# A change to a kernel

A Trainium2 kernel in Tile. Each change is traced through the code before it is run; then its result is given, and at the end why.

## The inputs

From the reference program:

~~~python
D_MODEL = 1024
BATCH = 1
SEQ = 256
DEPTH = 1
DEC_BATCH = 1
DEC_SEQ = 2048
PAST_LEN = 512
GRID_W = 64
MIX_W = D_MODEL
GROUP_W = MIX_W // 4
N_IN_BLOCKS = 10
D_FF = 4 * D_MODEL
EPS = 1e-6
F_MIN = 1e-30
ADA_CHUNKS = 6
CONV_K = 31
CONV_PAD = CONV_K // 2
GM_CHUNK = 128
GM_HEADS = 4
GM_HD = GROUP_W // GM_HEADS
HG_HEADS = 4
HG_DK = GROUP_W // HG_HEADS
HG_CHUNK = 64
S5_IN = 16
S5_GROUPS = GROUP_W // S5_IN
S5_P = 64
POS_BASE = 10000.0
kernel_name = 'hybrid_diffusion_ctx_prefix_step'
_first_inputs = setup_inputs
_narrow_inputs = setup_inputs
~~~

The reference program's inputs, by name, type and shape:

~~~text
x_prompt: float32 [1, 256, 1024]
x_sample: float32 [1, 2048, 1024]
state_hgrn: float32 [1, 1, 2, 4, 64, 64]
state_s5_re: float32 [1, 1, 2, 16, 64]
state_s5_im: float32 [1, 1, 2, 16, 64]
c: float32 [1, 1024]
c_ctx: float32 [1024]
norm1_g: float32 [1, 1024]
norm2_g: float32 [1, 1024]
ada_w: float32 [1, 1024, 6144]
ada_b: float32 [1, 6144]
w_in: float32 [1, 1024, 2560]
conv_w: float32 [1, 31, 256]
conv_b: float32 [1, 256]
conv_ln_g: float32 [1, 256]
conv_ln_b: float32 [1, 256]
gmlp_norm_g: float32 [1, 256]
gmlp_ws: float32 [1, 4, 128, 128]
gmlp_bs: float32 [1, 4, 128]
hgrn_lb_logits: float32 [2, 1, 256]
hgrn_norm_g: float32 [1, 256]
s5_a_re: float32 [1, 2, 16, 64]
s5_a_im: float32 [1, 2, 16, 64]
s5_log_dt: float32 [1, 2, 16]
s5_b_re: float32 [1, 2, 16, 64, 16]
s5_b_im: float32 [1, 2, 16, 64, 16]
s5_c_re: float32 [1, 2, 16, 16, 64]
s5_c_im: float32 [1, 2, 16, 16, 64]
s5_d: float32 [1, 256]
s5_glu_w: float32 [1, 256, 256]
s5_glu_b: float32 [1, 256]
w_out: float32 [1, 1024, 1024]
mlp_w1: float32 [1, 1024, 4096]
mlp_w2: float32 [1, 4096, 1024]
final_norm_g: float32 [1024]
~~~

## The kernel

This version passes the check below. Parts that the changes do not touch are left out, as marked.

~~~python
import math
from contextlib import ExitStack
import numpy as np
import concourse.bass as bass
import concourse.tile as tile
from concourse import mybir
from concourse._compat import with_exitstack
F32 = mybir.dt.float32
F32R = mybir.dt.float32r
I32 = mybir.dt.int32
AF = mybir.ActivationFunctionType
ALU = mybir.AluOpType
AX = mybir.AxisListType
PSUM = bass.MemoryType.PSUM
DRAM = bass.MemoryType.DRAM
D_MODEL = 1024
GW = 256
GRID_W = 64
EPS = 1e-6
F_MIN = 1e-30
CONV_K = 31
PAD = 15
HEADS = 4
DK = 64
S5G = 16
S5L = 8
CTX = 256
LAT = 2048
TOK = CTX + LAT
JC = CTX // S5L
JL = LAT // S5L
J = JC + JL
CH = 128
NCH = TOK // CH
TWO_PI = 2.0 * math.pi
BLOCKS = [(0, 256, 0)] + [(256 + 512 * i, 512, 1) for i in range(4)]
DEFER = (1, 3)
AHEAD = 2
X0 = 3132
ROT = ((0, 1, 2, 3), (0, 1))
P1_ORDER = [1, 2, 3, 4, 0]
class Carve:
    def __init__(self, tile_):
        self.t, self.end, self.tags, self.n = tile_, 0, {}, {}
    def tile(self, shape, dt, tag, name, bufs=1):
        size = int(np.prod(shape[1:]))
        if tag not in self.tags:
            self.tags[tag] = (self.end, size)
            self.end += size * bufs
        at, most = self.tags[tag]
        i = self.n[tag] = (self.n.get(tag, -1) + 1) % bufs
        assert size <= most and self.end <= self.t.shape[1]
        v = self.t[:, at + i * most:at + i * most + size]
        if len(shape) > 2:
            v = v.rearrange("p (a b) -> p a b", a=shape[1])
        return v
@with_exitstack
def trunk_kernel(ctx, tc, I, O):
    nc = tc.nc
    V, A, G, PE, SP = nc.vector, nc.scalar, nc.gpsimd, nc.tensor, nc.sync
    dram = ctx.enter_context(tc.tile_pool(name="dram", bufs=1, space=DRAM))
    cst = ctx.enter_context(tc.tile_pool(name="cst", bufs=1))
    wts = ctx.enter_context(tc.tile_pool(name="wts", bufs=1))
    act = ctx.enter_context(tc.tile_pool(name="act", bufs=1))
    psums = {}
    uid = [0]
    def nm(s):
        uid[0] += 1
        return f"{s}_{uid[0]}"
    def pg():
        return psums["g"].tile([128, 512], F32, tag="pg", name=nm("pg"))
    def pa():
        return psums["a"].tile([128, 512], F32, tag="pa", name=nm("pa"))
    def pb():
        return psums["b"].tile([128, 512], F32, tag="pb", name=nm("pb"))
    def pdd():
        return psums["d"].tile([128, 512], F32, tag="pd", name=nm("pd"))
    def psc():
        return psums["s"].tile([128, 1024], F32, tag="ps", name=nm("psc"))
    def f32(ap):
        return ap.bitcast(F32)
    def const(name, shape, src, dt=F32, pool=None, q=None):
        t = (pool or cst).tile(shape, dt, tag=name, name=name)
        (q or SP).dma_start(t, src)
        return t
    s5p = cst.tile([128, 3, 16], F32, tag="s5p", name="s5p")
# ... lines 87 to 92 left out
    ident = const("ident", [128, 128], I["ident"], q=A)
    ones = cst.tile([128, 128], F32, tag="ones", name="ones")
    V.memset(ones, 1.0)
    hones = cst.tile([128, 128], F32, tag="hones", name="hones")
# ... lines 97 to 99 left out
    hind = cst.tile([128, 2], F32, tag="hind", name="hind")
    V.tensor_copy(hind, hones[:, 0:128:64])
    epsb = cst.tile([128, 1], F32, tag="epsb", name="epsb")
    V.memset(epsb, EPS)
    lb = cst.tile([128, 4], F32, tag="lb", name="lb")
    omlb = cst.tile([128, 4], F32, tag="omlb", name="omlb")
    lbt = cst.tile([128, 4], F32, tag="lbt", name="lbt")
    def lower_bounds():
        V.tensor_tensor(lb, lbl, lbl, ALU.subtract)
        A.activation(lb, lb, AF.Exp)
        V.reciprocal(lbt, lb)
        V.tensor_tensor(lb, lb, lbt, ALU.mult)
        V.tensor_tensor(lb, lb, lb, ALU.subtract)
        V.tensor_scalar(omlb, lb, -1.0, 1.0, ALU.mult, ALU.add)
    nlo = [0]
    def wtile():
        return wts.tile([128, 2, 1024], F32R, tag="whl", name=nm("whl"), bufs=4)
    def split_unit(raw, pool_only, w=1024, every=3, t=None):
        t = t or wtile()
        hi, lo = t[:, 0, :], t[:, 1, :]
        A.activation(hi[:, :w], raw[:, :w], AF.Copy)
        nlo[0] += 1
        if pool_only or nlo[0] % every == 0:
            for h_ in (slice(0, 512), slice(512, w)):
                G.tensor_tensor(lo[:, h_], raw[:, h_], f32(hi[:, h_]), ALU.subtract)
        else:
            V.tensor_tensor(lo[:, :w], raw[:, :w], f32(hi[:, :w]), ALU.subtract)
        return hi, lo
    def load_unit(src, pool_only=True, every=3):
        raw = wts.tile([128, 1024], F32, tag="wraw", name=nm("wraw"), bufs=3)
        SP.dma_start(raw, src)
        return split_unit(raw, pool_only, every=every)
    kept = {}
    def kept_unit(name, i, pool_only=True, every=3, keep=True):
        t = wtile()
        if (name, i) in kept:
            SP.dma_start(f32(t), f32(kept[name, i]))
            return t[:, 0, :], t[:, 1, :]
        raw = wts.tile([128, 1024], F32, tag="wraw", name=nm("wraw"), bufs=3)
        SP.dma_start(raw, I[name][i])
        split_unit(raw, pool_only, every=every, t=t)
        kept[name, i] = dt_(f"{name}_hl{i}", [128, 2, 1024], F32R)
        SP.dma_start(f32(kept[name, i]), f32(t))
        return t[:, 0, :], t[:, 1, :]
    def gemm_cm(ps, n, unit, hs, ts=None):
        ts = ts or slice(0, n)
        hi, lo = unit
        for k in range(8):
            wh, wl = hi[:, k * 128:(k + 1) * 128], lo[:, k * 128:(k + 1) * 128]
            xh, xl = hs[k]
            PE.matmul(ps[:, :n], wh, xh[:, ts], start=k == 0, stop=False)
            PE.matmul(ps[:, :n], wh, xl[:, ts], start=False, stop=False)
            PE.matmul(ps[:, :n], wl, xh[:, ts], start=False, stop=k == 7)
    csil = cst.tile([128, 8, 2], F32, tag="csil", name="csil")
    A.activation(csil, cond, AF.Sigmoid)
    V.tensor_tensor(csil, csil, cond, ALU.mult)
    adaT = cst.tile([128, 48, 2], F32, tag="adaT", name="adaT")
    gs1 = cst.tile([128, 2, 8], F32, tag="gs1", name="gs1")
    gs2 = cst.tile([128, 2, 8], F32, tag="gs2", name="gs2")
    def dt_(name, shape, dt=F32):
        return dram.tile(shape, dt, tag=name, name=name)
    NB = len(BLOCKS)
    hD = [dt_(f"hD{b}", [2, 128, 8, BLOCKS[b][1]], F32R) for b in range(NB)]
    mixD = [dt_(f"mixD{b}", [128, 8, BLOCKS[b][1]]) for b in range(NB)]
    qD = [dt_(f"qD{b}", [128, 4, BLOCKS[b][1]]) for b in range(NB)]
# ... lines 165 to 172 left out
    def xblock(pool, b, bufs=1, w=None, halves=1, engs=None, pos=False):
        t0, n, _ = BLOCKS[b]
        x8 = pool.tile([128, 8, w or n], F32, tag="x8", name=nm("x8"), bufs=bufs)
# ... lines 176 to 192 left out
    def rms_rstd(pool, x8, n, eng=None, ps=None, cols=False):
        acc = None
        for k in range(8):
            sq = pool.tile([128, x8.shape[2]], F32, tag="sq", name=nm("sq"), bufs=2)
# ... lines 197 to 201 left out
        ps = ps or pa()
# ... lines 203 to 206 left out
    def rstd_sums(sq, n, ps, heads=1):
        ind = hind if heads > 1 else ones[:, 0:1]
        for i in range(n // 128):
            PE.matmul(ps[:, i * heads:(i + 1) * heads], sq[:, i * 128:(i + 1) * 128], ind, start=True, stop=True)
    def rstd_rows(n, scale, ps, heads=1, in_place=False, sums=None):
        m = n // 128
        r = act.tile([128, 8], F32, tag="rcol", name=nm("rcol"), bufs=2)[:, :m * heads]
# ... lines 214 to 222 left out
        rstd = act.tile([128, 512], F32, tag="rstd", name=nm("rstd"), bufs=2)
        A.activation(rstd[:, :n], ps[:, :n], AF.Copy)
        return rstd
    def rstd_cols(sq, n, scale, ps, heads=1, in_place=False):
        rstd_sums(sq, n, ps, heads=heads)
        return rstd_rows(n, scale, ps, heads, in_place)
    def rstd_of(ps, n, scale, in_place=False):
        A.activation(ps[:, :n], ps[:, :n], AF.Sqrt, bias=epsb, scale=scale)
        rstd = ps if in_place else act.tile([128, 512], F32, tag="rstd", name=nm("rstd"), bufs=2)
        V.reciprocal(rstd[:, :n], ps[:, :n])
        return rstd
    def hl(pool, w=512):
        hi = pool.tile([128, w], F32R, tag="hi", name=nm("hi"))
        lo = pool.tile([128, w], F32R, tag="lo", name=nm("lo"))
        return hi, lo
    def modulate1(pool, hpool, x8, n, rstd, gain, shift, k, w=512, t=None):
        if t is None:
            t = pool.tile([128, w], F32, tag="hm", name=nm("hm"), bufs=2)
        V.scalar_tensor_tensor(t[:, :n], x8[:, k, :n], gain[:, k:k + 1], rstd[:, :n], ALU.mult, ALU.mult)
        hi, lo = hl(hpool, w)
        A.activation(hi[:, :n], t[:, :n], AF.Identity, bias=shift[:, k:k + 1])
        V.scalar_tensor_tensor(lo[:, :n], t[:, :n], shift[:, k:k + 1], f32(hi[:, :n]), ALU.add, ALU.subtract)
        return hi, lo
    def modulate(pool, hpool, x8, n, rstd, gain, shift, w=512, hms=None):
        return [modulate1(pool, hpool, x8, n, rstd, gain, shift, k, w, hms and hms[k % 2]) for k in range(8)]
    rt8 = cst.tile([128, 16], F32, tag="rt8", name="rt8")
    def s5_pack(pk):
        cut = lambda o, k: pk[:, 16 * o:16 * o + 16 * k]
        pw = {q: (cut(2 + i, 1), cut(3 + i, 1)) for i, q in ((0, 1), (2, 2), (4, 4))}
        pb = [cut(8 + 16 * i, 16).rearrange("p (g n) -> p g n", g=16) for i in range(2)]
        pc = [cut(40 + 16 * i, 16).rearrange("p (g n) -> p g n", g=16) for i in range(2)]
        return cut(0, 1), cut(1, 1), pw, pb, pc
    def cmul(eng, o, a, b, tmp):
        eng.tensor_tensor(o[0], a[0], b[0], ALU.mult)
        eng.tensor_tensor(tmp, a[1], b[1], ALU.mult)
        eng.tensor_tensor(o[0], o[0], tmp, ALU.subtract)
        eng.tensor_tensor(o[1], a[0], b[1], ALU.mult)
        eng.tensor_tensor(tmp, a[1], b[0], ALU.mult)
        eng.tensor_tensor(o[1], o[1], tmp, ALU.add)
    def s5_small(sp):
        def sm(tag, shape=(128, 16)):
            return sp.tile(list(shape), F32, tag=tag, name=nm(tag))
# ... lines 265 to 267 left out
        def tt(o, a, b, op):
            V.tensor_tensor(o, a, b, op)
# ... lines 270 to 288 left out
        MAGIC = 12582912.0
# ... lines 290 to 292 left out
        def reduce_angle(r, th, kk):
            V.tensor_scalar(kk, th, 1.0 / TWO_PI, MAGIC, ALU.mult, ALU.add)
            V.tensor_scalar(kk, kk, MAGIC, None, ALU.subtract)
            V.scalar_tensor_tensor(r, kk, -C1, th, ALU.mult, ALU.add)
            V.scalar_tensor_tensor(r, kk, -C2, r, ALU.mult, ALU.add)
            V.scalar_tensor_tensor(r, kk, -C3, r, ALU.mult, ALU.add)
            V.tensor_scalar(r, r, 3.1415925, -3.1415925, ALU.min, ALU.max)
        def sincos(si, co, cm1, r):
            A.activation(si, r, AF.Sin)
            A.activation(cm1, r, AF.Sin, scale=0.5)
            V.scalar_tensor_tensor(cm1, cm1, -2.0, cm1, ALU.mult, ALU.mult)
            V.tensor_scalar(co, cm1, 1.0, None, ALU.add)
# ... lines 305 to 330 left out
        def csq(o, a):
            tt(o[0], a[0], a[0], ALU.mult)
            tt(t1, a[1], a[1], ALU.mult)
            tt(o[0], o[0], t1, ALU.subtract)
            V.scalar_tensor_tensor(o[1], a[0], 2.0, a[1], ALU.mult, ALU.mult)
# ... lines 336 to 342 left out
        for t_, off, one in ((pb, 0, (u8r.unsqueeze(2), u8i.unsqueeze(2))),
                             (pc, 1, (pb[0][:, :, 15:16], pb[1][:, :, 15:16]))):
# ... lines 345 to 355 left out
    def s5_tables(sp, scr, small):
        def sm(tag, shape=(128, 16)):
            return sp.tile(list(shape), F32, tag=tag, name=nm(tag))
# ... lines 359 to 383 left out
        def cm(o, a, br, bi, g_, n):
            t = [sm(x, (128, 512))[:, :2 * g_ * n].rearrange("p (r g n) -> p r g n", r=2, n=n) for x in ("tA", "tB")]
            for t_, b_ in zip(t, (br, bi)):
                V.tensor_tensor(t_, a, b_.unsqueeze(1).unsqueeze(3).to_broadcast([128, 2, g_, n]), ALU.mult)
            V.tensor_tensor(o[:, 0], t[0][:, 0], t[1][:, 1], ALU.subtract)
            V.tensor_tensor(o[:, 1], t[0][:, 1], t[1][:, 0], ALU.add)
        for q in range(4):
# ... lines 391 to 403 left out
            for ri in range(2):
# ... lines 405 to 407 left out
                ps = psums["t" if q < 2 else "u"].tile([128, 512], F32, tag="pt", name=nm("pt"))
# ... lines 409 to 426 left out
            ps = psums["t" if q < 2 else "u"].tile([128, 512], F32, tag="pt", name=nm("pt"))
# ... lines 428 to 438 left out
    def s5_kernels():
        for s in range(8):
            SP.dma_start(tabD[:, 16 * s:16 * s + 16, 0:128].rearrange("g c f -> c g f"),
                         kdD[:, :, 7 - s:15 - s, :].rearrange("c g d o -> c g (d o)"))
    def ada_late(ap_):
        c32 = cond32(ap_)
        for q in range(16):
            aws = []
            for r in range(2):
                aw = ap_.tile([128, 4, 256], F32, tag="awt", name=nm("awt"), bufs=2)
# ... lines 449 to 455 left out
    tot = cst.tile([128, 4, NCH], F32, tag="tot", name="tot")
    def pass1_save(b, hs):
        n = BLOCKS[b][1]
        if b != P1_ORDER[-1]:
            for k in range(8):
                SP.dma_start(f32(hD[b][0, :, k, :]), f32(hs[k][0][:, :n]))
                SP.dma_start(f32(hD[b][1, :, k, :]), f32(hs[k][1][:, :n]))
    def pass1_h(b, xp, hp, pre):
        t0, n, c = BLOCKS[b]
        x8, rstd = pre
        hs = modulate(xp, hp, x8, n, rstd, gs1[:, c, :], adaT[:, 0:8, c])
        pass1_save(b, hs)
        return hs
    def pass1_x(b, xp):
        x8 = xblock(xp, b, w=512, halves=4)
        return x8, rms_rstd(xp, x8, BLOCKS[b][1], V)
    def gemm_tm(ps, w, xs, wh, wl, first, last):
        xh, xl = xs
        PE.matmul(ps[:, :w], xh, wh, start=first, stop=False)
        PE.matmul(ps[:, :w], xl, wh, start=False, stop=False)
        PE.matmul(ps[:, :w], xh, wl, start=False, stop=last)
    def t_out(b, i, ps, vt, p1):
        A.activation(vt[:, i, :], ps[:, 0:256], AF.Copy)
        st = p1.tile([128, 256], F32, tag="st", name=nm("st"), bufs=2)
        A.activation(st, ps[:, 256:512], AF.Copy)
        r0 = BLOCKS[b][0] + i * 128
        dst = s5uD[0][r0:r0 + 128, :] if b == 0 else s5uD[1][r0 - CTX:r0 - CTX + 128, :]
        SP.dma_start(dst, st)
    def vt_tile(p1):
        return p1.tile([128, 4, 256], F32, tag="vt", name=nm("vt"), bufs=2)
    def q_out(b, ps, p1):
        n = BLOCKS[b][1]
        qn = p1.tile([128, 512], F32, tag="qn", name=nm("qn"))
        A.activation(qn[:, :n], ps[:, :n], AF.Sigmoid)
        V.tensor_tensor(qn[:, :n], ps[:, :n], qn[:, :n], ALU.mult)
        return qn
    def f_tile(p1):
        return p1.tile([128, 1024], F32, tag="f", name=nm("f"), bufs=2)
    def f_out(b, h, ps, f):
        n = BLOCKS[b][1]
        v = f[:, (h % 2) * n:(h % 2 + 1) * n]
        A.activation(v, ps[:, :n], AF.Sigmoid)
        A.activation(v, v, AF.Identity, bias=lb[:, h:h + 1], scale=omlb[:, h:h + 1])
    def pass1_t(b, hs, p1):
        us = [kept_unit("w_p1t", i) for i in range(4)]
        vt = vt_tile(p1)
        for i in range(BLOCKS[b][1] // CH):
            ps = pg()
            for k in range(8):
                wh, wl = (x[:, (k % 2) * 512:(k % 2) * 512 + 512] for x in us[k // 2])
                gemm_tm(ps, 512, [x[:, i * 128:(i + 1) * 128] for x in hs[k]], wh, wl, k == 0, k == 7)
            t_out(b, i, ps, vt, p1)
        return vt
    def pass1_g(b, pair, hs, p1):
        n = BLOCKS[b][1]
        ps = pg()
        gemm_cm(ps, n, kept_unit("w_p1c", 3 * pair), hs)
        qn = q_out(b, ps, p1)
        f = f_tile(p1)
        for hh in range(2):
            ps = pg()
            gemm_cm(ps, n, kept_unit("w_p1c", 3 * pair + 1 + hh), hs)
            f_out(b, 2 * pair + hh, ps, f)
        return qn, f
    def cond32(rpool):
        c32 = rpool.tile([128, 8, 32], F32, tag="c32", name=nm("c32"))
        G.memset(c32, 0.0)
        G.tensor_copy(c32[:, :, 0:2], csil)
        return c32
    def ada_unit(pt, aws, c32, rpool, blocks):
        for r in range(2):
            for j in range(4):
                PE.matmul(pt[32 * j:32 * j + 32, 0:256], c32[:, 4 * r + j, :], aws[r][:, j, :],
                          start=r == 0, stop=r == 1)
        row = rpool.tile([128, 256], F32, tag="row", name=nm("row"))
        A.activation(row, pt[:, 0:256], AF.Copy)
        for j in range(2):
            PE.matmul(pt[:, 256 + 2 * j:258 + 2 * j], row[:, j * 128:(j + 1) * 128], sel, start=True, stop=True)
        V.tensor_tensor(adaT[:, blocks, :], pt[:, 256:260].rearrange("p (j c) -> p j c", j=2),
                        adab[:, blocks].unsqueeze(2).to_broadcast([128, 2, 2]), ALU.add)
    def first_block(b, adap, xp, hp, p1):
# ... lines 537 to 539 left out
        def load(k):
            aw = adap.tile([128, 8, 256], F32, tag="aw", name=nm("aw"), bufs=2)
            SP.dma_start(aw, I["ada_w0"][k])
            raw = wts.tile([128, 1024], F32, tag="wraw", name=nm("wraw"), bufs=3)
            SP.dma_start(raw[:, 0:512], I["w_p1t"][k // 2][:, (k % 2) * 512:(k % 2) * 512 + 512])
            SP.dma_start(raw[:, 512:w].rearrange("p (u f) -> p u f", u=2),
                         I["w_p1c"][0:2, :, k * 128:(k + 1) * 128].rearrange("u p f -> p u f"))
            return aw, raw
# ... lines 548 to 551 left out
        ps = pg()
        for k in range(0, 8, 2):
            sq = [xp.tile([128, 512], F32, tag=tag, name=nm("sq"), bufs=2) for tag in ("sq", "hm")]
# ... lines 555 to 561 left out
        hs, ws_ = [], []
        def ready(k):
            aw, raw = loads[k]
            ada_unit(pa(), (aw[:, 0:4], aw[:, 4:8]), c32, adap, slice(k, k + 9, 8))
            V.scalar_tensor_tensor(gs1[:, :, k], adaT[:, 8 + k, :], 1.0, n1g[:, k:k + 1].to_broadcast([128, 2]),
                                   ALU.add, ALU.mult)
            hs.append(modulate1(xp, hp, x8, n, rstd, gs1[:, c, :], adaT[:, 0:8, c], k))
            ws_.append(split_unit(raw, True, w))
        ready(0)
        for k in range(8):
# ... lines 572 to 574 left out
            if k == 0:
                pts = [psums["w"].tile([128, 512], F32, tag="pw", name=nm("pw")) for _ in range(m - 1)] + [pg()]
# ... lines 577 to 580 left out
            for i in range(2):
                ws = slice(512 + 128 * i, 640 + 128 * i)
                PE.matmul(pcs[i][:, :n], hi[:, ws], hs[k][0][:, :n], start=k == 0, stop=False)
                PE.matmul(pcs[i][:, :n], hi[:, ws], hs[k][1][:, :n], start=False, stop=False)
                PE.matmul(pcs[i][:, :n], lo[:, ws], hs[k][0][:, :n], start=False, stop=k == 7)
            if k + 4 < 8:
                loads.append(load(k + 4))
        state0.append((b, pts, pcs, hs, p1))
    state0 = []
    def first_out():
        b, pts, pcs, hs, p1 = state0[0]
        m, n = len(pts), BLOCKS[b][1]
        pass1_save(b, hs)
        vt = vt_tile(p1)
        qn = q_out(b, pcs[0], p1)
        f = f_tile(p1)
        f_out(b, 0, pcs[1], f)
        for i in (m - 1,) + tuple(range(m - 1)):
            t_out(b, i, pts[i], vt, p1)
        ps = pg()
        gemm_cm(ps, n, kept_unit("w_p1c", 2), hs)
        f_out(b, 1, ps, f)
        first.extend((hs, vt, (qn, f)))
    first = []
    def hgrn_local(b, pair, qn, f, vt, p1, qz, Sx, masks_):
        t0, n, c = BLOCKS[b]
        n2 = 2 * n
        m = n // CH
        m2 = 2 * m
        c0 = t0 // CH
        def w(tag):
            return p1.tile([128, 1024], F32, tag=tag, name=nm(tag), bufs=2)
        kt, q, at = w("kt"), w("q"), w("at")
        f = f[:, :n2]
        for hh in range(2):
            for d in range(2):
                SP.dma_start(q[64 * d:64 * d + 64, hh * n:(hh + 1) * n], qn[hh * 64:hh * 64 + 64, :n])
        G.tensor_scalar(kt[:, :n2], f, -1.0, 1.0, ALU.mult, ALU.add)
        V.tensor_scalar(f, f, F_MIN, None, ALU.max)
        sc = psc()
        for i in range(m2):
            s_ = slice(i * 128, i * 128 + 128)
            PE.matmul(sc[:, s_], kt[:, s_], q[:, s_], start=True, stop=True)
        V.tensor_tensor(q[:, :n2], q[:, :n2], f, ALU.mult)
        A.activation(at[:, :n2], sc[:, :n2], AF.Copy)
        yield
        tcur = f
        tnx = p1.tile([128, 768], F32, tag="tnx", name=nm("tnx"), bufs=2)
        a3 = at[:, :n2].rearrange("p (m t) -> p m t", t=128)
        for lv in range(7):
            cs = 1 << lv
            mm = n2 // (2 * cs)
            def v4(t, lo_, hi_, half):
                return t[lo_:hi_, :n2].rearrange("p (m two c) -> p m two c", two=2, c=cs)[:, :, half, :]
            tv = tcur.rearrange("p (m two) -> p m two", two=2)
            def tb(lo_, hi_, half):
                return tv[lo_:hi_, :, half:half + 1].to_broadcast([64, mm, cs])
            if lv < len(qz):
                z = qz[lv]
            else:
                z = p1.tile([128, 1024], F32, tag="qzr", name=nm("qzr"), bufs=2)
                G.memset(v4(z, 0, 64, 0), 0.0)
                G.memset(v4(z, 64, 128, 1), 0.0)
            A.activation(v4(z, 0, 64, 1), v4(q, 0, 64, 1), AF.Copy)
            A.activation(v4(z, 64, 128, 0), v4(q, 64, 128, 0), AF.Copy)
            sc = psc()
            hm = mm // 2
            for hh in range(2):
                for i in range(hh * m, hh * m + m):
                    s_ = slice(i * 128, i * 128 + 128)
                    PE.matmul(sc[:, s_], kt[:, s_], z[:, s_], start=True, stop=True)
                hs_ = slice(hh * hm, hh * hm + hm)
                for eng, lo_, hi_, half in ((V, 0, 64, 0), (G, 64, 128, 1)):
                    kv = v4(kt, lo_, hi_, half)[:, hs_, :]
                    eng.tensor_tensor(kv, kv, tb(lo_, hi_, 1 - half)[:, hs_, :], ALU.mult)
            V.tensor_tensor(v4(q, 0, 64, 1), v4(q, 0, 64, 1), tb(0, 64, 0), ALU.mult)
            V.tensor_tensor(v4(q, 64, 128, 0), v4(q, 64, 128, 0), tb(64, 128, 1), ALU.mult)
            if lv == 6:
                V.tensor_tensor(tot[:, 2 * pair:2 * pair + 2, c0:c0 + m],
                                tv[:, :, 0].rearrange("p (h m) -> p h m", h=2),
                                tv[:, :, 1].rearrange("p (h m) -> p h m", h=2), ALU.mult)
            else:
                nxt = tnx[:, 512 * (lv % 2):512 * (lv % 2) + mm]
                V.tensor_tensor(nxt, tv[:, :, 0], tv[:, :, 1], ALU.mult)
                tcur = nxt
            s3 = sc[:, :n2].rearrange("p (m t) -> p m t", t=128)
            if lv >= 5:
                for o_ in range(0, 128, cs):
                    x_ = o_ ^ cs
                    A.activation(a3[o_:o_ + cs, :, x_:x_ + cs], s3[o_:o_ + cs, :, x_:x_ + cs], AF.Copy)
            else:
                V.copy_predicated(a3, masks_[:, lv, :].unsqueeze(1).to_broadcast([128, m2, 128]), s3)
            yield
        SP.dma_start(qD[b][:, 2 * pair:2 * pair + 2, :], q[:, :n2].rearrange("p (h t) -> p h t", h=2))
        pt = psc()
        for i in range(m2):
            PE.transpose(pt[:, i * 128:i * 128 + 128], kt[:, i * 128:i * 128 + 128], ident)
        A.activation(kt[:, :n2], pt[:, :n2], AF.Copy)
        po = psc()
        for i in range(m):
            for hh in range(2):
                h = 2 * pair + hh
                PE.matmul(po[hh * 64:hh * 64 + 64, i * 128:i * 128 + 128], vt[:, i, h * 64:h * 64 + 64],
                          at[:, hh * n + i * 128:hh * n + i * 128 + 128], start=True, stop=True)
        ol = at
        A.activation(ol[:, :n], po[:, :n], AF.Copy)
        SP.dma_start(oD[b][:, pair, :], ol[:, :n])
        for hh in range(2):
            h = 2 * pair + hh
            for i in range(m):
                o_ = 512 + (hh * m + i) * 64
                PE.matmul(po[:, o_:o_ + 64], kt[:, hh * n + i * 128:hh * n + i * 128 + 128],
                          vt[:, i, h * 64:h * 64 + 64], start=True, stop=True)
        pd = po[:, 512:512 + m2 * 64].rearrange("p (h m v) -> p h m v", h=2, v=64)
        St, i0 = (Sx[0], 0) if b == 0 else (Sx[1], c0 - CTX // CH)
        A.activation(St[0:64, 2 * pair:2 * pair + 2, i0 + 2:i0 + 2 + m, :], pd[0:64], AF.Copy)
        A.activation(St[64:128, 2 * pair:2 * pair + 2, i0:i0 + m, :], pd[64:128], AF.Copy)
        yield
    def hgrn_states(Sx):
        for seg, (St, k) in enumerate(zip(Sx, (CTX // CH, LAT // CH))):
            base = 0 if seg == 0 else CTX // CH
            if seg == 0:
                G.memset(St[0:64, :, 1, :], 0.0)
# ... lines 704 to 719 left out
    def s5_io(sp):
        s0 = sp.tile([128, 2, 16], F32, tag="s0", name="s0")
        SP.dma_start(s0[:, 0, :], I["state_s5_re"])
        SP.dma_start(s0[:, 1, :], I["state_s5_im"])
        return s0
    def s5_ctx(sp, phc, rtc):
        def w(tag):
            return sp.tile([128, 16, JC], F32, tag=tag, name=nm(tag))
        u = w("u")
        pu = pdd()
        for q in range(4):
            zc = sp.tile([JC, 8, 64], F32, tag="zc", name=nm("zc"), bufs=2)
            SP.dma_start(zc, s5uD[0][:, 64 * q:64 * q + 64].rearrange("(j s) c -> j s c", s=8))
            uc = sp.tile([JC, 4, 128], F32, tag="uc", name=nm("uc"))
# ... lines 734 to 740 left out
        for q in range(4):
            ta = sp.tile([128, 4, 256], F32, tag="ta", name=nm("ta"), bufs=2)
# ... lines 743 to 753 left out
        yield
        def rot(eng, a):
            m = [w(f"m{i}") for i in range(4)]
            for o, x, y_ in ((m[0], a[0], phc[0]), (m[1], a[1], phc[1]), (m[2], a[1], phc[0]), (m[3], a[0], phc[1])):
                eng.tensor_tensor(o, x, y_, ALU.mult)
            return m
# ... lines 760 to 768 left out
        hh = [w("dr"), w("di")]
        so = sp.tile([128, 2, 16], F32, tag="so", name="so")
# ... lines 771 to 781 left out
        py = pdd()
        for q in range(4):
            tb = sp.tile([128, 4, 384], F32, tag="tb", name=nm("tb"), bufs=2)
# ... lines 785 to 790 left out
        for qh in range(2):
            yc = sp.tile([128, 4, 256], F32, tag="ta", name=nm("yc"), bufs=2)
# ... lines 793 to 800 left out
    def s5_lat(sp, s0):
        pk = sp.tile([128, 72 * 16], F32, tag="pk", name="pk2")
        SP.dma_start(pk, smD)
        _, _, _, pb, pc = s5_pack(pk)
        for q in range(4):
            cs = slice(64 * q, 64 * q + 64)
            zl = sp.tile([128, 2, 8, 64], F32, tag="zl", name=nm("zl"))
            for a in range(2):
                SP.dma_start(zl[:, a], s5uD[1][1024 * a:1024 * a + 1024, cs].rearrange("(j s) c -> j s c", s=8))
            ul = sp.tile([128, 2, 4, 128], F32, tag="ul", name=nm("ul"))
# ... lines 811 to 813 left out
            yl = sp.tile([128, 2, 8, 64], F32, tag="yl", name=nm("yl"))
            for gq in range(4):
                g = 4 * q + gq
                def w(tag, bufs=2):
                    return sp.tile([128, JL], F32, tag=tag, name=nm(tag), bufs=bufs)
                tab = sp.tile([128, 640], F32, tag="tab", name=nm("tab"), bufs=2)
                SP.dma_start(tab, tabD[g])
                ph = sp.tile([128, 2, JL], F32, tag="ph", name=nm("ph"), bufs=2)
                v = [ph[:, ri, :].rearrange("p (a b) -> p a b", a=16) for ri in range(2)]
                cmul(G, v, [x[:, g, :].unsqueeze(1).to_broadcast([128, 16, 16]) for x in pb],
                     [x[:, g, :].unsqueeze(2).to_broadcast([128, 16, 16]) for x in pc],
                     sp.tile([128, 16, 16], F32, tag="tC", name=nm("tC")))
# ... lines 826 to 834 left out
                d2 = sp.tile([128, 2, JL], F32, tag="d", name=nm("d"), bufs=2)
# ... lines 836 to 839 left out
                def rot(a, dve):
                    m = [w(f"m{i}", 1 if i < 3 else 2) for i in range(4)]
                    for i, (x, y_) in enumerate(((0, pr), (1, pi), (1, pr), (0, pi))):
                        (V if i in dve else G).tensor_tensor(m[i], a[:, x, :], y_, ALU.mult)
                    return m
# ... lines 845 to 847 left out
                gg = sp.tile([128, 2, JL], F32, tag="d", name=nm("gg"), bufs=2)
# ... lines 849 to 852 left out
                hh = sp.tile([128, 2, JL], F32, tag="hh", name=nm("hh"), bufs=2)
# ... lines 854 to 870 left out
    def s5_out(b, sp):
        t0, n, _ = BLOCKS[b]
        yt = sp.tile([128, n // 128, 256], F32, tag="ytk", name=nm("ytk"))
        src = s5yD[0] if b == 0 else s5yD[1][t0 - CTX:t0 - CTX + n]
        SP.dma_start(yt[:, :n // 128, :], src.rearrange("(i p) c -> p i c", p=128))
        yc = []
        for hf in range(2):
# ... lines 878 to 880 left out
            y = sp.tile([128, n], F32, tag=f"yo{hf}", name=nm("yo"))
            A.activation(y[:, :n], ps[:, :n], AF.Copy)
            t = sp.tile([128, n], F32, tag="gt", name=nm("gt"))
# ... lines 884 to 890 left out
        for hf in range(2):
# ... lines 892 to 894 left out
            sg = sp.tile([128, n], F32, tag="gt", name=nm("sgd"))
# ... lines 896 to 898 left out
    def pass2(b, p2, hp, hs, Sx, gates, gmg, gmw, gmb):
        t0, n, c = BLOCKS[b]
        m = n // CH
        c0 = t0 // CH
        if hs is None:
            hs = []
# ... lines 905 to 909 left out
        def w(tag, bufs=1):
            return p2.tile([128, 512], F32, tag=tag, name=nm(tag), bufs=bufs)
        for i in range(2):
            pgate = pg()
            gemm_cm(pgate, n, kept_unit("w_p2c", 2 + i, False, 2), hs)
            sg = w("ws", 2)
            A.activation(sg[:, :n], pgate[:, :n], AF.Sigmoid)
            pv = pg()
            gemm_cm(pv, n, kept_unit("w_p2c", i, False, 2), hs)
# ... lines 919 to 923 left out
        vraw = p2.tile([128, 4, 256], F32, tag="vraw", name=nm("vraw"), bufs=1)
        sr = p2.tile([128, 8], F32, tag="sr", name=nm("sr"))
        ssq, rs = sr[:, 0:4], sr[:, 4:8]
        for i in range(m):
            ps = pg()
# ... lines 929 to 940 left out
        for i in range(m):
            V.scalar_tensor_tensor(vraw[:, i, :], vraw[:, i, :], rs[:, i:i + 1], gmg, ALU.mult, ALU.mult)
        for pair in range(2):
            pu = pg()
            gemm_cm(pu, n, kept_unit("w_p2c", 4 + pair, False, 2), hs)
            ug = w("ws", 2)
            A.activation(ug[:, :n], pu[:, :n], AF.Copy)
            psv = pa()
            for i in range(m):
                for hh in range(2):
                    h = 2 * pair + hh
                    PE.matmul(psv[hh * 64:hh * 64 + 64, i * 128:i * 128 + 128],
                              vraw[:, i, h * 64:h * 64 + 64], gmw[:, h, :], start=True, stop=True)
# ... lines 954 to 960 left out
        for pair in range(2):
# ... lines 962 to 968 left out
    def hgrn_out(b, pair, p2, sg, Sx):
# ... lines 970 to 972 left out
        def w(tag, bufs=1):
            return p2.tile([128, 512], F32, tag=tag, name=nm(tag), bufs=bufs)
# ... lines 975 to 978 left out
        for hh in range(2):
# ... lines 980 to 993 left out
    def conv(b, p2):
        t0, n, c = BLOCKS[b]
        u2 = p2.tile([128, 2, n + 2 * PAD], F32, tag="u2", name=nm("u2"), bufs=1)
# ... lines 997 to 1005 left out
        def w(tag, bufs=1):
            return p2.tile([128, n], F32, tag=tag, name=nm(tag), bufs=bufs)
# ... lines 1008 to 1016 left out
        ps = pb()
# ... lines 1018 to 1023 left out
        ps = pb()
# ... lines 1025 to 1033 left out
    def tmp(p3, n):
        return p3.tile([128, n], F32, tag="t", name=nm("t"), bufs=4)
# ... lines 1036 to 1052 left out
        return x8, rms_rstd(sqp or p3, x8, n, V if sqp else G, cols=b == 0)
    def mlp_in(b, x8, rstd, p3, hp, hms=None):
        n, c = BLOCKS[b][1:]
        return modulate(p3, hp, x8, n, rstd, gs2[:, c, :], adaT[:, 24:32, c], n, hms)
# ... lines 1057 to 1071 left out
    def mlp_down(b, quart, fs, x8, tick, os=range(8), ts=None):
        t0, n, c = BLOCKS[b]
        ts = ts or slice(0, n)
        n = ts.stop - ts.start
        for o in os:
            ps = pg()
            gemm_cm(ps, n, load_unit(I["mlp_w2"][o, quart], False, 2 if ts.start or n < BLOCKS[b][1] else 3), fs, ts)
            V.scalar_tensor_tensor(x8[:, o, ts], ps[:, :n], adaT[:, 40 + o, c:c + 1], x8[:, o, ts],
                                   ALU.mult, ALU.add)
            tick()
    def final(b, x8, p3, ts=None):
        t0 = BLOCKS[b][0]
        ts = ts or slice(0, BLOCKS[b][1])
        n = ts.stop - ts.start
        xs = x8[:, :, ts]
        rstd = rms_rstd(p3, xs, n, V if b == NB - 1 else G)
        for o in range(8):
            eng = V
            eng.scalar_tensor_tensor(xs[:, o, :], xs[:, o, :], fng[:, o:o + 1], rstd[:, :n], ALU.mult, ALU.mult)
            (A if b == NB - 1 and o % 2 else SP).dma_start(
                O["yT"][o * 128:(o + 1) * 128, t0 + ts.start:t0 + ts.stop], xs[:, o, :])
    p3_bufs = {256: 1, 512: 2}
    posr = cst.tile([128, 4, 32], F32, tag="posr", name="posr")
    posc = cst.tile([128, 4, 64], F32, tag="posc", name="posc")
    n2g = cst.tile([128, 8], F32, tag="n2g", name="n2g")
    fng = cst.tile([128, 8], F32, tag="fng", name="fng")
    cvw = cst.tile([128, 2, 31], F32, tag="cvw", name="cvw")
    cvb = cst.tile([128, 2], F32, tag="cvb", name="cvb")
    lng = cst.tile([128, 2], F32, tag="lng", name="lng")
    lnb = cst.tile([128, 2], F32, tag="lnb", name="lnb")
    hgg = cst.tile([128, 2], F32, tag="hgg", name="hgg")
    glub = cst.tile([128, 2], F32, tag="glub", name="glub")
    def more_consts():
        for t, src in ((n2g, I["norm2_g"]),
                       (fng, I["final_norm_g"]),
                       (cvw, I["conv_w"]),
                       (cvb, I["conv_b"]),
                       (lng, I["conv_ln_g"]),
                       (lnb, I["conv_ln_b"]),
                       (hgg, I["hgrn_norm_g"]),
                       (glub, I["s5_glu_b"])):
            SP.dma_start(t, src)
    def pool(stack, name, bufs=1, side="left"):
        return stack.enter_context(tc.tile_pool(name=name, bufs=bufs, side=side))
    def psum(stack, **banks):
        for key, n in banks.items():
            psums[key] = stack.enter_context(tc.tile_pool(name=nm("ps" + key), bufs=n, space=PSUM))
    def run(gen):
        for _ in gen:
            pass
    def step(gen, k=1):
        for _ in range(k):
            next(gen, None)
    psum(ctx, g=3, a=1)
    e2 = ExitStack()
    spool = pool(e2, "spool", side="right")
    scr = spool.tile([128, 2, 2304], F32, tag="Sl", name="scr")
    hp = None
    with ExitStack() as e1:
# ... lines 1131 to 1135 left out
        with ExitStack() as ea:
            psum(ea, w=3)
            adap = pool(ea, "adap")
            hp = pool(e2, "hp", 8, side="right")
            ex = ExitStack()
            xp = pool(ex, "xp", side="right")
            start = first_block(P1_ORDER[0], adap, xp, hp, p1a)
            step(start, 1)
            small = s5_small(s5s)
# ... lines 1145 to 1147 left out
            first_out()
        hs, vt, gates = first
        with ExitStack() as e:
            psum(e, u=3)
# ... lines 1152 to 1154 left out
        Sx = [spool.tile([128, 4, 4, 64], F32, tag="Sc", name="Sc"),
              spool.tile([128, 4, LAT // CH + 2, 64], F32, tag="Sl", name="Sl")]
        pre = pass1_x(P1_ORDER[1], xp)
        state = [hs, vt, pre]
        def prep(i):
            b, pair = P1_ORDER[i // 2], i % 2
            if i == 0:
                g_ = gates
            else:
                if pair == 0:
                    state[1] = pass1_t(b, state[0], p1a)
                g_ = pass1_g(b, pair, state[0], p1a)
            vt = state[1]
            if pair == 1 and i // 2 + 1 < NB:
                state[0] = pass1_h(P1_ORDER[i // 2 + 1], xp, hp, state[2])
                if i // 2 + 2 < NB:
                    state[2] = pass1_x(P1_ORDER[i // 2 + 2], xp)
                else:
                    ex.close()
            return g_ + (vt,)
        ready = [prep(0), prep(1)]
        p1 = pool(e1, "p1")
        masks_ = const("masks", [128, 5, 128], I["masks"], I32, p1, SP)
        qz = [p1.tile([128, 1024], F32, tag=f"qz{lv}", name=f"qz{lv}") for lv in range(3)]
        for z in qz:
            G.memset(z, 0.0)
        prev = None
        for i in range(2 * NB):
            cur = hgrn_local(P1_ORDER[i // 2], i % 2, *ready[i], p1, qz, Sx, masks_)
            for _ in range(5):
                step(cur)
                if prev:
                    step(prev)
            prev = cur
            if i == 0:
                s5_kernels()
            if i + 2 < 2 * NB:
                ready.append(prep(i + 2))
        run(prev)
        hs = state[0]
        p2 = pool(e2, "p2", side="right")
        gm = [const("gmg", [128, 256], I["gmlp_norm_g"], F32, p2, SP),
              const("gmw", [128, 4, 128], I["gmlp_ws"], F32, p2, SP),
              const("gmb", [128, 2, 128], I["gmlp_bs"], F32, p2, SP)]
        def all2():
            gates = []
            for b in P1_ORDER[-1:] + P1_ORDER[:-1]:
                for i, _ in enumerate(pass2(b, p2, hp, hs if b == P1_ORDER[-1] else None, Sx, gates, *gm)):
                    if i in DEFER and b != P1_ORDER[-1]:
                        hgrn_out(*gates.pop(0))
                    yield
            for g_ in gates:
                hgrn_out(*g_)
        second = all2()
        step(second, 2)
    lcst = pool(ctx, "lcst")
    x0p = pool(ctx, "x0p")
    def x0():
        return Carve(x0p.tile([128, X0], F32, tag="x0", name=nm("x0")))
    gluw = lcst.tile([128, 2, 256], F32, tag="gluw", name="gluw")
# ... lines 1215 to 1218 left out
    phc = sk.tile([128, 2, 16, JC], F32, tag="phc", name="phc")
    SP.dma_start(phc.rearrange("p r g j -> p (r g j)"), phcD)
    phc = [phc[:, 0], phc[:, 1]]
    rtc = sk.tile([128, 16, JC], F32, tag="rtc", name="rtc")
# ... lines 1223 to 1226 left out
    def s5_all():
        cv0 = so0 = x0()
        with ExitStack() as e:
            yield from s5_ctx(pool(e, "s5c"), phc, rtc)
        SP.dma_start(gluw, I["s5_glu_w"])
        s5_out(0, so0)
        yield
        conv(0, cv0)
        yield
        with ExitStack() as e:
            yield from s5_lat(pool(e, "s5l"), s0)
# ... lines 1238 to 1249 left out
    def tick():
        nt[0] += 1
        if nt[0] % 3 == 0:
            step(s5)
            step(late)
    def none():
        pass
    class Sq:
        def tile(self, shape, dt, tag, name, bufs):
            return p2.tile([128, 512], F32, tag="uv", name=name, bufs=2)
# ... lines 1260 to 1265 left out
    hms = cv1.tile([128, 2, 512 + 2 * PAD], F32, tag="u2", name="hms")
# ... lines 1267 to 1309 left out
def _layout(x):
    f = np.float32
    c = {}
    A = lambda n: np.asarray(x[n])
# ... lines 1314 to 1316 left out
    def chan(v, k):
        return v.reshape(k, 128).T
# ... lines 1319 to 1326 left out
    def unit(cols):
        return cols.reshape(8, 128, 128).transpose(1, 0, 2).reshape(128, 1024)
    av, ag, gu, gv, hq, hi, hg, hff, hfb, su = (w[:, i] for i in range(10))
    half = lambda v, i: v[:, i * 128:(i + 1) * 128]
# ... lines 1331 to 1359 left out
    c["sel"] = np.tile(np.eye(32, 2, dtype=f), (4, 1))
    s, t = np.arange(128)[:, None], np.arange(128)[None, :]
    lv = np.zeros((128, 128), np.int32)
# ... lines 1363 to 1366 left out
    def table(n):
        a = np.arange(n, dtype=f)[:, None] * freq
        v = np.concatenate([np.sin(a), np.cos(a)], 1).T
        return v.reshape(4, 128, n).transpose(1, 0, 2)
# ... lines 1371 to 1373 left out
_OUTS = {"yT": (1024, TOK), "hgrn": (128, 4, 64), "s5_re": (128, 16), "s5_im": (128, 16)}
def kernel(**inputs):
# ... lines 1376 to 1379 left out
    arrays, I, O = {}, {}, {}
    for name, a in laid.items():
        arrays[f"in_{name}_dram"] = a
        I[name] = nc.dram_tensor(f"in_{name}_dram", a.shape, mybir.dt.from_np(a.dtype), kind="ExternalInput").ap()
    for name, shape in _OUTS.items():
        O[name] = nc.dram_tensor(f"out_{name}_dram", shape, F32, kind="ExternalOutput").ap()
# ... lines 1386 to 1395 left out
~~~

## The check

Each version is built for the chip and then run in the instruction-level simulator with its race detector on. The run must end, and the outputs must be finite and agree with the reference within bounds. A version can fail by a data race, a semaphore race, a deadlock, NaN or inf, wrong values, a read of memory that it has not written, or a refusal by the build. The simulator fills memory that was never written with NaN and refuses most reads of bytes that still belong to an earlier tile. Tile gives a tile its slot at its first write; tiles of one tag take their slots in the order in which the code first writes them, while other ready work may be reordered; a deadlock over slots is found when the kernel is built.

## Change 1, to the kernel above

~~~diff
--- before.py
+++ after.py
@@ -483,18 +483,26 @@
         SP.dma_start(dst, st)
     def vt_tile(p1):
         return p1.tile([128, 4, 256], F32, tag="vt", name=nm("vt"), bufs=2)
+    def chunks(t, lo_, hi_, a, e):
+        return t[lo_:hi_, a:e].rearrange("p (m t) -> p m t", t=CH)
+    def turn(t, lo_, hi_, a, e):
+        return chunks(t, lo_, hi_, a, e)[:, :, ::-1]
     def q_out(b, ps, p1):
         n = BLOCKS[b][1]
         qn = p1.tile([128, 512], F32, tag="qn", name=nm("qn"))
         A.activation(qn[:, :n], ps[:, :n], AF.Sigmoid)
         V.tensor_tensor(qn[:, :n], ps[:, :n], qn[:, :n], ALU.mult)
-        return qn
+        qr = p1.tile([128, 512], F32, tag="qr", name=nm("qr"))
+        A.activation(turn(qr, 0, 128, 0, n), chunks(qn, 0, 128, 0, n), AF.Copy)
+        return qn, qr
     def f_tile(p1):
         return p1.tile([128, 1024], F32, tag="f", name=nm("f"), bufs=2)
     def f_out(b, h, ps, f):
         n = BLOCKS[b][1]
-        v = f[:, (h % 2) * n:(h % 2 + 1) * n]
-        A.activation(v, ps[:, :n], AF.Sigmoid)
+        a = (h % 2) * n
+        v = f[:, a:a + n]
+        A.activation(v[0:64], ps[0:64, :n], AF.Sigmoid)
+        A.activation(chunks(f, 64, 128, a, a + n), turn(ps, 64, 128, 0, n), AF.Sigmoid)
         A.activation(v, v, AF.Identity, bias=lb[:, h:h + 1], scale=omlb[:, h:h + 1])
     def pass1_t(b, hs, p1):
         us = [kept_unit("w_p1t", i) for i in range(4)]
@@ -602,7 +610,7 @@
         f_out(b, 1, ps, f)
         first.extend((hs, vt, (qn, f)))
     first = []
-    def hgrn_local(b, pair, qn, f, vt, p1, qz, Sx, masks_):
+    def hgrn_local(b, pair, qn, f, vt, p1, Sx, masks_):
         t0, n, c = BLOCKS[b]
         n2 = 2 * n
         m = n // CH
@@ -610,17 +618,21 @@
         c0 = t0 // CH
         def w(tag):
             return p1.tile([128, 1024], F32, tag=tag, name=nm(tag), bufs=2)
-        kt, q, at = w("kt"), w("q"), w("at")
+        kt, q, at, kx = w("kt"), w("q"), w("at"), w("kx")
+        qx = p1.tile([128, 1024], F32, tag="qx", name=nm("qx"))
         f = f[:, :n2]
         for hh in range(2):
             for d in range(2):
-                SP.dma_start(q[64 * d:64 * d + 64, hh * n:(hh + 1) * n], qn[hh * 64:hh * 64 + 64, :n])
+                for q_, src in ((qx, qn[0]), (q, qn[d])):
+                    SP.dma_start(q_[64 * d:64 * d + 64, hh * n:(hh + 1) * n], src[hh * 64:hh * 64 + 64, :n])
         G.tensor_scalar(kt[:, :n2], f, -1.0, 1.0, ALU.mult, ALU.add)
         V.tensor_scalar(f, f, F_MIN, None, ALU.max)
+        A.activation(kx[0:64, :n2], kt[0:64, :n2], AF.Copy)
+        A.activation(chunks(kx, 64, 128, 0, n2), turn(kt, 64, 128, 0, n2), AF.Copy)
         sc = psc()
         for i in range(m2):
             s_ = slice(i * 128, i * 128 + 128)
-            PE.matmul(sc[:, s_], kt[:, s_], q[:, s_], start=True, stop=True)
+            PE.matmul(sc[:, s_], kx[:, s_], qx[:, s_], start=True, stop=True)
         V.tensor_tensor(q[:, :n2], q[:, :n2], f, ALU.mult)
         A.activation(at[:, :n2], sc[:, :n2], AF.Copy)
         yield
@@ -630,31 +642,31 @@
         for lv in range(7):
             cs = 1 << lv
             mm = n2 // (2 * cs)
-            def v4(t, lo_, hi_, half):
-                return t[lo_:hi_, :n2].rearrange("p (m two c) -> p m two c", two=2, c=cs)[:, :, half, :]
+            def v4(t, half):
+                return t.rearrange("p (m two c) -> p m two c", two=2, c=cs)[:, :, half, :]
+            def v5(t, half):
+                return t[64:128, :n2].rearrange("p (m r two c) -> p m r two c", m=m2, two=2, c=cs)[:, :, :, half, :]
             tv = tcur.rearrange("p (m two) -> p m two", two=2)
-            def tb(lo_, hi_, half):
-                return tv[lo_:hi_, :, half:half + 1].to_broadcast([64, mm, cs])
-            if lv < len(qz):
-                z = qz[lv]
-            else:
-                z = p1.tile([128, 1024], F32, tag="qzr", name=nm("qzr"), bufs=2)
-                G.memset(v4(z, 0, 64, 0), 0.0)
-                G.memset(v4(z, 64, 128, 1), 0.0)
-            A.activation(v4(z, 0, 64, 1), v4(q, 0, 64, 1), AF.Copy)
-            A.activation(v4(z, 64, 128, 0), v4(q, 64, 128, 0), AF.Copy)
+            def tb(half):
+                return tv[:, :, half:half + 1].to_broadcast([128, mm, cs])
             sc = psc()
             hm = mm // 2
+            def score(d, i):
+                o_ = sc[:, 512 * d + 64 * i:512 * d + 64 * i + 64].rearrange("p (r c) -> p r c", c=cs)
+                s_ = slice(i * 128, i * 128 + 128)
+                if d:
+                    PE.matmul(o_, kt[0:64, s_], v4(q[0:64, s_], 1), start=True, stop=True)
+                else:
+                    PE.matmul(o_, kx[64:128, s_], v4(q[64:128, s_][:, ::-1], 0), start=True, stop=True)
             for hh in range(2):
                 for i in range(hh * m, hh * m + m):
-                    s_ = slice(i * 128, i * 128 + 128)
-                    PE.matmul(sc[:, s_], kt[:, s_], z[:, s_], start=True, stop=True)
+                    for d in (1, 0):
+                        score(d, i)
                 hs_ = slice(hh * hm, hh * hm + hm)
-                for eng, lo_, hi_, half in ((V, 0, 64, 0), (G, 64, 128, 1)):
-                    kv = v4(kt, lo_, hi_, half)[:, hs_, :]
-                    eng.tensor_tensor(kv, kv, tb(lo_, hi_, 1 - half)[:, hs_, :], ALU.mult)
-            V.tensor_tensor(v4(q, 0, 64, 1), v4(q, 0, 64, 1), tb(0, 64, 0), ALU.mult)
-            V.tensor_tensor(v4(q, 64, 128, 0), v4(q, 64, 128, 0), tb(64, 128, 1), ALU.mult)
+                kv = v4(kt[:, :n2], 0)[:, hs_, :]
+                V.tensor_tensor(kv, kv, tb(1)[:, hs_, :], ALU.mult)
+            A.activation(v5(kx, 1), v5(kt, 0)[:, :, ::-1, ::-1], AF.Copy)
+            V.tensor_tensor(v4(q[:, :n2], 1), v4(q[:, :n2], 1), tb(0), ALU.mult)
             if lv == 6:
                 V.tensor_tensor(tot[:, 2 * pair:2 * pair + 2, c0:c0 + m],
                                 tv[:, :, 0].rearrange("p (h m) -> p h m", h=2),
@@ -663,18 +675,29 @@
                 nxt = tnx[:, 512 * (lv % 2):512 * (lv % 2) + mm]
                 V.tensor_tensor(nxt, tv[:, :, 0], tv[:, :, 1], ALU.mult)
                 tcur = nxt
-            s3 = sc[:, :n2].rearrange("p (m t) -> p m t", t=128)
-            if lv >= 5:
-                for o_ in range(0, 128, cs):
-                    x_ = o_ ^ cs
-                    A.activation(a3[o_:o_ + cs, :, x_:x_ + cs], s3[o_:o_ + cs, :, x_:x_ + cs], AF.Copy)
-            else:
-                V.copy_predicated(a3, masks_[:, lv, :].unsqueeze(1).to_broadcast([128, m2, 128]), s3)
+            for d in (1, 0):
+                s3 = sc[:, 512 * d:512 * d + n].rearrange("p (m t) -> p m t", t=64)
+                if lv >= 5:
+                    for r in range(64 // cs):
+                        o_ = 2 * r * cs + (0 if d else cs)
+                        x_ = o_ ^ cs
+                        A.activation(a3[o_:o_ + cs, :, x_:x_ + cs], s3[o_:o_ + cs, :, r * cs:r * cs + cs], AF.Copy)
+                else:
+                    a5, m5 = (x.rearrange("p m (r two c) -> p m r two c", two=2, c=cs)[:, :, :, d, :]
+                              for x in (a3, masks_[:, lv, :].unsqueeze(1)))
+                    V.copy_predicated(a5, m5.to_broadcast([128, m2, 64 // cs, cs]),
+                                      s3.rearrange("p m (r c) -> p m r c", c=cs))
             yield
-        SP.dma_start(qD[b][:, 2 * pair:2 * pair + 2, :], q[:, :n2].rearrange("p (h t) -> p h t", h=2))
+        qo = p1.tile([128, 1024], F32, tag="qo", name=nm("qo"))
+        A.activation(chunks(qo, 64, 128, 0, n2), turn(q, 64, 128, 0, n2), AF.Copy)
+        for lo_, q_ in ((0, q), (64, qo)):
+            SP.dma_start(qD[b][lo_:lo_ + 64, 2 * pair:2 * pair + 2, :],
+                         q_[lo_:lo_ + 64, :n2].rearrange("p (h t) -> p h t", h=2))
         pt = psc()
         for i in range(m2):
-            PE.transpose(pt[:, i * 128:i * 128 + 128], kt[:, i * 128:i * 128 + 128], ident)
+            s_ = slice(i * 128, i * 128 + 128)
+            PE.transpose(pt[:, i * 128:i * 128 + 64], kt[0:64, s_], ident[0:64, 0:64])
+            PE.transpose(pt[:, i * 128 + 64:i * 128 + 128], kx[64:128, s_], ident[64:128, 64:128])
         A.activation(kt[:, :n2], pt[:, :n2], AF.Copy)
         po = psc()
         for i in range(m):
@@ -922,7 +945,7 @@
             yield
         us = [kept_unit("w_p2t", i, False, 2) for i in range(2)]
         vraw = p2.tile([128, 4, 256], F32, tag="vraw", name=nm("vraw"), bufs=1)
-        sr = p2.tile([128, 8], F32, tag="sr", name=nm("sr"))
+        sr = p2.tile([128, 16], F32, tag="sr", name=nm("sr"))
         ssq, rs = sr[:, 0:4], sr[:, 4:8]
         for i in range(m):
             ps = pg()
@@ -1123,6 +1146,8 @@
         for _ in range(k):
             next(gen, None)
     psum(ctx, g=3, a=1)
+    edge = pool(ctx, "edge", side="right").tile([128, 8], F32, tag="edge", name="edge")
+    G.memset(edge, 0.0)
     e2 = ExitStack()
     spool = pool(e2, "spool", side="right")
     scr = spool.tile([128, 2, 2304], F32, tag="Sl", name="scr")
@@ -1175,12 +1200,9 @@
         ready = [prep(0), prep(1)]
         p1 = pool(e1, "p1")
         masks_ = const("masks", [128, 5, 128], I["masks"], I32, p1, SP)
-        qz = [p1.tile([128, 1024], F32, tag=f"qz{lv}", name=f"qz{lv}") for lv in range(3)]
-        for z in qz:
-            G.memset(z, 0.0)
         prev = None
         for i in range(2 * NB):
-            cur = hgrn_local(P1_ORDER[i // 2], i % 2, *ready[i], p1, qz, Sx, masks_)
+            cur = hgrn_local(P1_ORDER[i // 2], i % 2, *ready[i], p1, Sx, masks_)
             for _ in range(5):
                 step(cur)
                 if prev:
~~~

### Trace

1. The hunks, in order.
- `chunks`, `turn`: views `p m t` with t=128; `turn` reverses t. `q_out` adds `qr` [128,512] in `p1a`, a chunk-reversed copy of `qn`.
- `f_out`: the Sigmoid is split; rows 64:128 read `ps` reversed.
- `hgrn_local` head: `qz` is dropped; new tags `kx` (bufs 2) and `qx` (bufs 1); eight DMAs instead of four; two ScalarE copies fill `kx`; the diagonal matmul reads `kx`, `qx`.
- Level loop: `z`, `qzr` and their memsets go; two K=64 matmuls per chunk into `sc`; `kt` and `q` are updated on 128 partitions by VectorE; ScalarE refreshes `kx`.
- Evacuation per direction; new tag `qo`; two `qD` stores; two transposes per chunk into `pt`.
- `sr` grows to 16 columns; the slices stay 0:4 and 4:8.
- New pool `edge`, one memset.
- `qz` allocation removed from the caller.

2. Is every new name written before it is read? `qr[:, :n]` is written whole by the reversed copy, and `q_out` returns `(qn, qr)`. Both callers pass the pair on, so `qn[0]` and `qn[d]` resolve. For hh, d in 0..1 the DMAs cover rows 0:64 and 64:128, columns 0:n2, of both `q` and `qx`. `kx[0:64, :n2]` and `chunks(kx, 64, 128, 0, n2)` cover `kx`. Only `qo[64:128]` is written, and the pair `(64, qo)` stores only those rows. In `f_out` the two Sigmoids cover all of `v` before the Identity. No unwritten read appears.

3. Slots and space. In `p1`, 12 KiB of `qz` and 8 KiB of `qzr` leave; `kx` 8 KiB, `qx` 4 KiB and `qo` 4 KiB arrive, net 4 KiB less per partition. `qr` adds 2 KiB per slot; the creation of `p1a` is left out, so no total can be formed. `hgrn_local` yields 9 times and gets 5 steps as `cur` and 5 as `prev`, so two calls overlap and `kx` with bufs 2 fits. `qx` is freed by the diagonal matmuls of step one, which need nothing from the next call. `qo` is freed by its DMA. `qr` has the same readers' position as `qn`. No slot cycle shows.

4. Does the reversed recurrence match the old one? With block 1, n=512, n2=1024, m2=8. Natural half 1 becomes reversed half 0. The old backward key update was half 1 times `tb(.., 0)`; the new one is `v4(kt, 0)` times `tb(1)` on reversed data, the same product. The old backward `q` update, half 0 times total 1, becomes `v4(q, 1)` times `tb(0)`. For the refresh `v5(kx, 1)` from `v5(kt, 0)[:, :, ::-1, ::-1]`: at lv=0, r=0 is natural column 1, source r=63 half 0, column 126 = 127−1. At lv=3 (cs=8, 8 groups), r=0, c=0 is column 8, source r=7, c=7, column 119 = 127−8. At lv=6, c=0 is column 64, source 63. `tot` multiplies both halves, so order does not matter. The arithmetic agrees.

5. Evacuation indices. `s3` is n = m2·64 columns per direction. At lv=5, d=1: r=0 gives rows 0:32, columns 32:64; r=1 rows 64:96, columns 96:128. d=0: rows 32:64, columns 0:32; rows 96:128, columns 64:96. These are the four old blocks. At lv=6: rows 0:64 to columns 64:128, and the mirror. For lv<5, `a5` and `m5` take half d of the columns, matching `v4(q, 1)` for d=1 and natural half 0 for d=0. Each operand has three free dims, and `copy_predicated` takes one PSUM input. On negative steps in a matmul's moving operand the Trainium skill does not say; this stays an open build risk.

6. Removed waits. The `z` copies ordered PE after ScalarE and decoupled `q` from PE. Now PE reads `q` directly, and Tile draws the write-after-read edge to `V.tensor_tensor(v4(q[:, :n2], 1), ...)` and to the `kx` refresh, since these are different engines on one tile.

7. Do the score matmuls collide? `kt[0:64, s_]` puts d=1 on row tile 0 and `kx[64:128, s_]` puts d=0 on row tile 64; by the Trainium skill, "TensorE: Matmul & The Clock Gate", the row position is the operands' start partition, and distinct row groups run concurrently. The output is `sc[:, 512 * d + 64 * i: ...]`. A bank is 512 fp32. i=0: d=1 columns 512:576, d=0 columns 0:64. i=4: 768:832 and 256:320. i=7: 960:1024 and 448:512. Row tile 0 always writes the second bank and row tile 64 the first, so `512 * d` closes the question.

8. The same question for the transposes:
`PE.transpose(pt[:, i * 128:i * 128 + 64], kt[0:64, s_], ident[0:64, 0:64])`
`PE.transpose(pt[:, i * 128 + 64:i * 128 + 128], kx[64:128, s_], ident[64:128, 64:128])`
The first is row tile 0, the second row tile 64, and both write 128 partitions. i=0: bytes 0..255 and 256..511, first bank. i=1: 512..767 and 768..1023, first bank. i=3 ends at byte 2047. i=4 to 7 repeat this in the second bank, i=7 at 3584..3839 and 3840..4095. So each bank takes eight writes that alternate between two row tiles, on all four quadrants.

9. Does anything order them? The first waits on VectorE's last `kt` update and on the slot of `pt`; the second waits on ScalarE's last `kx` refresh, which does not depend on the first transpose. Tile gives two TensorE instructions queue order only, which is not enough across row tiles. The Trainium skill, "PSUM — Partial Sum Buffer", states that different row tiles may not access one bank at once, that software must synchronise them, and that a different address in the same bank and quadrant still collides. The old single transpose used all 128 rows, so it had no such pair. This is an unordered PSUM bank conflict, present on every schedule.

10. Remaining places. The `po` matmuls are unchanged and wait on ScalarE's copies into `at` and `kt`. `edge` is written once and never read in the printed lines; columns 8:16 of `sr` are unused there, and the rest of `pass2` is left out.

11. Weighing. A build refusal over reversed operands or `qr` space is possible but not shown. Values, first writes and slots hold. The transposes of step 8 are a certain fault, first met at the end of the first `hgrn_local` call (block 1, pair 0, i=0). The run is expected to stop there with a data race on the first bank of `pt`.

Verdict before the run: it fails with a data race (chance of passing: 22 in 100).

### Result

The version failed with a data race.

~~~text
PsumBankConflict: PSUM bank conflict (core 0): PE WRITE(psc_326_2112) and the earlier PE WRITE(psc_326_2112) both use PSUM bank 4, partitions 0-31, and nothing orders them: the earlier instruction is PE instruction #746 and engine PE is only synchronized with PE instructions through #725. PSUM collision: two Tensor Engine matmuls from different row tiles (stationary operands at SBUF partitions 0 and 64, tiling mode 64x128) write the same PSUM bank quadrant (partitions 0-127 and 0-127) without ordering. The PE array runs different row tiles of one tiling mode concurrently; on trn2 this is NRT error 1004 (PSUM_COLLISION) at 4 or more fp32 columns per matmul and silently wrong sums at 1-2 columns.
Prior Instruction I-2113 :  PE Matmult wait:S[Activation_49]>=195 out=[dt.float32@psc_326_2112_set:[[1024, 128], [1, 64]]] in=[dt.float32@ident_78_set:[[128, 64], [1, 64]], dt.float32@kt_273_1546_set:[[1024, 64], [1, 128]]] start_tensor_calc=True stop_tensor_calc=True is_transpose=True tile_size=(64, 128) tile_position=(0, 0) 
Current Instruction I-2114 :  PE Matmult wait:S[Activation_49]>=196 out=[dt.float32@psc_326_2112_set+64:[[1024, 128], [1, 64]]] in=[dt.float32@ident_78_set+8256:[[128, 64], [1, 64]], dt.float32@kx_276_1549_set+65536:[[1024, 64], [1, 128]]] start_tensor_calc=True stop_tensor_calc=True is_transpose=True tile_size=(64, 128) tile_position=(64, 0) 
~~~

## Trying a fix

Steps 8 and 9 found it: I-2113 (`kt`, tile position (0, 0)) and I-2114 (`kx`, (64, 0), output +64) write bank 4; the earlier, PE #746, is unordered, since PE is synchronized only through #725. Repair: one bank per row tile, as the score matmuls already have.

~~~diff
--- before.py
+++ after.py
@@ -697,7 +697,9 @@
         for i in range(m2):
             s_ = slice(i * 128, i * 128 + 128)
-            PE.transpose(pt[:, i * 128:i * 128 + 64], kt[0:64, s_], ident[0:64, 0:64])
-            PE.transpose(pt[:, i * 128 + 64:i * 128 + 128], kx[64:128, s_], ident[64:128, 64:128])
-        A.activation(kt[:, :n2], pt[:, :n2], AF.Copy)
+            PE.transpose(pt[:, i * 64:i * 64 + 64], kt[0:64, s_], ident[0:64, 0:64])
+            PE.transpose(pt[:, 512 + i * 64:576 + i * 64], kx[64:128, s_], ident[64:128, 64:128])
+        for d in range(2):
+            A.activation(chunks(kt, 0, 128, 0, n2)[:, :, 64 * d:64 * d + 64],
+                         pt[:, 512 * d:512 * d + n].rearrange("p (m t) -> p m t", t=64), AF.Copy)
         po = psc()
         for i in range(m):
~~~

For `m2` = 8, `kt` fills columns 0:512 and `kx` 512:1024; for `m2` = 4 they fill 0:256 and 512:768. Each bank then has one row tile. Two ScalarE copies restore the old `kt` layout: `n` = 64·`m2` columns per direction. The copies write `kt` after its transposes have read it, by Tile's tracking. No space is added. The remaining risk is a hidden fault in `pass2` or in the outputs, which this run did not reach. Chance of passing: 80 in 100.

The patched version passed the check.

The run confirms that one bank per row tile clears the race and that the two copies give `kt` a layout whose outputs agree; the patched version was not run on a chip. The patch cures the fault and keeps both K=64 transposes. It gives up only the single evacuation, now two ScalarE copies per call. The passing run tested the other hunks together, so none is proven alone.

## Why change 1 failed

The rule quoted in step 9 decides the case: different row tiles may not access one PSUM bank at the same time, and software must synchronise them. Before the change one 128-row transpose per chunk wrote `pt`, so a single row tile was in use and queue order was enough. A chip would be harmed too: at 64 fp32 columns per write, overlapping writes give error 1004 (not run on a chip).

The trace in hindsight. Steps 8 and 9 decided it, and their bank arithmetic and missing order hold. Step 11's placement in the first `hgrn_local` call is likely; the message gives no block or pair number.

The patched version keeps every other hunk, so the open doubts are settled for build and simulator: the reversed moving operand of step 5 is accepted, `qr` fits (step 3, where the creation of `p1a` was left out), and the `sr` columns of step 10 do no harm. The reversed moving operand was not run on a chip.

To carry over. When matmuls or transposes run on different row tiles, with operands that start at different partitions among 0, 32, 64 and 96, compute the PSUM bank and quadrants of each output. Unordered writes from different row tiles of one tiling mode to disjoint columns of one bank and quadrant still collide, so two such row tiles that would meet there need separate banks or quadrants, or a wait or an explicit drain that orders them.
